# A change to a kernel

A Trainium2 kernel in Tile. Each change is traced through the code before it is run; then its result is given, and at the end why.

## The inputs

From the reference program:

~~~python
D_MODEL = 1024
BATCH = 1
SEQ = 256
DEPTH = 2
HEAD_DIM = 64
N_Q_A = 16
N_KV_A = 2
GROUP_A = N_Q_A // N_KV_A
WINDOW = 128
BLOCK = 128
N_H_B = 16
ROT_DIM = HEAD_DIM // 4
ROPE_THETA = 500000.0
D_FF = -(-8 * D_MODEL // (3 * 256)) * 256
N_MIXERS = 2
N_A = (DEPTH + 1) // 2
N_B = DEPTH // 2
QKV_A = (N_Q_A + 2 * N_KV_A) * HEAD_DIM
QKV_B = 3 * N_H_B * HEAD_DIM
EPS = 1e-6
DEPTH_2 = 1
D_MIX = D_MODEL
D_A = D_MIX // 2
D_B = D_MIX - D_A
N_HEADS_A = 8
HEAD_DIM_A = D_A // N_HEADS_A
N_GROUPS_B = 8
GROUP_DIM_B = D_B // N_GROUPS_B
CHUNK = 128
CONV_WIDTH = 31
D_IN = 2 * D_A + 2 * D_B
D_FF_2 = -(-8 * D_MODEL // (3 * 256)) * 256
N_MOD = 6
_drawn_inputs = setup_inputs
def setup_inputs(seed=0):
    out = dict(first_inputs(seed))
    for name, value in second_inputs(seed + 1).items():
        if name != "x":
            out[name + "_2"] = value
    return out
def setup_inputs(seed=0):
    import zlib
    import numpy as np
    out = dict(_drawn_inputs(seed))
    spreads = {}
    factors = {'ada_b': 3.793,
     'norm1_g': 4.121,
     'q_norm_a': 8.0,
     'k_norm_a': 8.0,
     'sinks_a': 6.178,
     'b_in_2': 6.057,
     'a_ln_g_2': 18.811,
     'a_ln_b_2': 43.473,
     'b_conv_b_2': 4.953,
     'b_gn_g_2': 7.866,
     'b_gn_b_2': 40.211,
     'out_norm_a_g_2': 3.547,
     'out_norm_b_g_2': 2.994,
     'a_spatial_b_2': 4.201,
     'norm2_g_2': 4.137,
     'ada_f_b_2': 2.717}
    for name, (base, spread) in spreads.items():
        noise = np.random.default_rng([zlib.crc32(name.encode()), seed]).standard_normal(out[name].shape)
        drawn = base * np.exp(spread * noise) if base else spread * noise
        out[name] = __import__('jax').numpy.asarray(drawn.astype(out[name].dtype))
    for name, factor in factors.items():
        out[name] = (out[name] * factor).astype(out[name].dtype)
    return out
~~~

## The kernel

This version passes the check below. Parts that the changes do not touch are left out, as marked.

~~~python
from contextlib import ExitStack
import numpy as np
import concourse.bass as bass
import concourse.tile as tile
from concourse import mybir
from concourse._compat import with_exitstack
F32 = mybir.dt.float32
F32R = mybir.dt.float32r
I32 = mybir.dt.int32
AF = mybir.ActivationFunctionType
ALU = mybir.AluOpType
PSUM = bass.MemoryType.PSUM
# ... lines 13 to 26 left out
W = ("w", "wo", "wq")
# ... lines 28 to 44 left out
def block_kernel(ctx: ExitStack, tc: tile.TileContext, T: dict, out: bass.AP):
# ... lines 46 to 49 left out
    raw_p = ctx.enter_context(tc.tile_pool(name="raw", bufs=NRAW))
    hl_p = ctx.enter_context(tc.tile_pool(name="hl", bufs=NHL))
    acc_p = ctx.enter_context(tc.tile_pool(name="accs", bufs=2))
# ... lines 53 to 56 left out
    held, adds, turns = [], [], []
# ... lines 58 to 69 left out
        if any(e[0] == tag for e in adds):
            flush_adds()
        cyc["i"] += 1
        cyc["used"][tag] = cyc["i"]
        cyc["tag"] = tag
        if hold:
            held.append(tag)
        return ps_p.tile([P, 512], F32, tag=f"ps{tag}", name=name)
    def accs(name):
        return [ps_p.tile([P, 2, 256], F32, tag=f"acc{b}", name=f"{name}{b}") for b in range(4)]
    items = []
    state = {"dma": 0, "prep": 0, "half": 0}
    ready = []
    def issue_dma():
        j = state["dma"]
        if j >= len(items):
            return
        state["dma"] += 1
        it = items[j]
        t = raw_p.tile([P, 2048], F32, tag="raw", name=f"raw{j}")
        v = t[:, :it["a"] * it["b"]].rearrange("p (a b) -> p a b", a=it["a"])
        if it["kind"] == "wo":
            for h, s in enumerate(it["src"]):
                sp.dma_start(v[64 * h:64 * h + 64], s)
        elif it["kind"] == "adaS":
            for g in range(2):
                sp.dma_start(t.rearrange("p (k g f) -> p k g f", k=8, g=2)[:, :, g], it["src"][:, :, g])
        else:
            sp.dma_start(v, it["src"])
        it["t"] = t
    def half(name):
        return (hl_p.tile([P, 1024], F32R, tag="hi", name="hi" + name),
                hl_p.tile([P, 1024], F32R, tag="lo", name="lo" + name))
    def split_w(hi, lo, src, later=None):
        if state.get("dve"):
            dve.tensor_copy(hi, src)
        else:
            act.activation(hi, src, AF.Copy)
        low = lambda: dve.tensor_tensor(lo, src, hi.bitcast(F32), op=ALU.subtract)
        low() if later is None else later.append(low)
    def prep_one(later=None, kinds=("adaS", "ada") + W):
        j = state["prep"]
        while j < state["dma"] and (items[j].get("done") or items[j]["kind"] not in kinds):
            j += 1
        if j >= state["dma"]:
            return None
        it = items[j]
        kind, t = it["kind"], it["t"]
        done = True
        assert kind not in W or len(ready) < NHL
        if kind == "wq":
            hi, lo = half(f"q{j}")
            for a in range(2):
                src = t[:, a * 512:(a + 1) * 512].rearrange("p (t d) -> p t d", d=64)
                oh, ol = (x.rearrange("p (t a d) -> p t a d", a=2, d=64)[:, :, a, :] for x in (hi, lo))
                split_w(oh, ol, src, later)
            hi2, lo2 = half(f"k{j}")
            split_w(hi2[:, :256], lo2[:, :256], t[:, D:1280], later)
            ready.append((hi, lo))
            ready.append((hi2, lo2))
        elif kind in W:
            h = state["half"]
            hi, lo = half(f"{j}_{h}")
            split_w(hi, lo, t[:, h * 1024:(h + 1) * 1024], later)
            ready.append(tuple(x.rearrange("p (a b) -> p a b", a=it["a"] // 2) for x in (hi, lo)))
            state["half"] = 1 - h
            done = h == 1
        else:
            it["run"](t)
        if done:
            finish(it, later)
        return kind
    def finish(it, later=None):
        it["done"] = True
        while state["prep"] < len(items) and items[state["prep"]].get("done"):
            state["prep"] += 1
            issue_dma() if later is None else later.append(issue_dma)
    def prep(n=3, on_dve=False):
        n = min(n, NHL - len(ready))
        state["dve"] = on_dve
        while n > 0:
            k = prep_one()
            if k is None:
                break
            n -= k in W
        state["dve"] = False
    def get():
        tick()
        while len(ready) < 2:
            if prep_one() is None:
                assert prep_one(kinds=("adap",)) is not None
        return ready.pop(0), ready.pop(0)
    def mm3(o, wh, wl, h, start, stop):
        hh, hl = h
        pe.matmul(o, wh, hh, start=start, stop=False, skip_group_check=True)
        pe.matmul(o, wh, hl, start=False, stop=False, skip_group_check=True)
        pe.matmul(o, wl, hh, start=False, stop=stop, skip_group_check=True)
    def wk(w, k, per, cols):
        hi, lo = w[k // per]
        return hi[:, k % per, cols], lo[:, k % per, cols]
    fillers = []
    def fill(n):
        for _ in range(min(n, len(fillers))):
            fillers.pop(0)()
    cst = const.tile([P, N_CONST], F32, name="cst")
    ident = cst[:, C_ID:C_ID + P]
    ropeP = cst[:, C_ROPE:C_ROPE + P]
    invf, eps, halfpi, eps64 = (cst[:, C_COL + i:C_COL + i + 1] for i in range(4))
    ones1k = const.tile([P, P], F32, name="ones1k")
    ones512 = const.tile([P, P], F32, name="ones512")
    bd64 = const.tile([P, P], F32, name="bd64")
    bd2 = const.tile([P, 2], F32, name="bd2")
    mask = tmp.tile([P, 3 * P], F32, tag="xs1", name="mask", bufs=1)
    stA = const.tile([P, P], F32, name="stA")
    stC = const.tile([P, P], F32, name="stC")
    colA = const.tile([P, P], F32, name="colA")
    colB = const.tile([P, P], F32, name="colB")
    colC = const.tile([P, P], F32, name="colC")
    colD = const.tile([P, P], F32, name="colD")
    def rows(ap):
        return ap.rearrange("(n p) -> n p", p=P)
    A0, A1, A2, A3, A5 = 0, 8, 16, 64, 80
    B0, B1, B2, B3, B4 = 0, 48, 96, 104, 112
    C0, C1, C2, C3, C4, C5, C6, C7 = 0, 16, 32, 36, 40, 44, 48, 52
    cond = const.tile([P, 16], F32, name="cond")
    bias_of = {"f0": colC[:, C0:C0 + 8], "f1": colC[:, C0 + 8:C0 + 16]}
    for g in range(6):
        bias_of[f"0{g}"] = colA[:, A2 + 8 * g:A2 + 8 * g + 8]
        bias_of[f"1{g}"] = colB[:, B0 + 8 * g:B0 + 8 * g + 8]
        bias_of[f"2{g}"] = colB[:, B1 + 8 * g:B1 + 8 * g + 8]
    groups, mods, open_groups, gtag = {}, {}, [], {}
    ones32 = const.tile([P, 32], F32, name="ones32")
    sel2 = const.tile([P, 2], F32, name="sel2")
    def mod(key):
        while key not in mods:
            if adds or turns:
                tick()
            elif fillers:
                fill(1)
            elif prep_one() is None:
                assert prep_one(kinds=("adap",)) is not None
        return mods[key]
    def columns(key, rows4):
        m = const.tile([P, 8], F32, name=f"mod_{key}")
        row = tmp.tile([P, 256], F32, tag="h32", name="adarow", bufs=4)
        act.activation(row, rows4[:, :256], AF.Copy)
        def turn():
            r = ps(f"cols_{key}")
            for h in range(2):
                pe.transpose(r[:, h * P:(h + 1) * P], row[:, h * P:(h + 1) * P], ident)
            def add():
                dve.tensor_tensor(m.rearrange("p (q h) -> p h q", h=2),
                                  r[:, :256].rearrange("p (h x) -> p h x", h=2)[:, :, 0:P:32],
                                  bias_of[key].rearrange("p (q h) -> p h q", h=2), op=ALU.add)
                mods[key] = m
            adds.append((cyc["tag"], add))
        turns.append([2, turn])
    def ada_item(key, src, col0, j, c0, kind):
        on_pe = kind == "adap"
        def run(t):
            if j == 0:
                if key in ("02", "03"):
                    groups[key] = ps_p.tile([P, 512], F32, tag="acc0", name=f"accp_{key}")
                elif on_pe:
                    groups[key] = ps(f"accp_{key}", hold=True)
                else:
                    while len(open_groups) > 1:
                        fill(1)
                    open_groups.append(key)
                    groups[key] = acc_p.tile([P, 1024], F32, tag="acc", name=f"acc_{key}")
            g = groups[key]
            for k in range(2):
                i = c0 + 2 * j + k
                tk = t[:, k * 1024:(k + 1) * 1024]
                if on_pe:
# ... lines 245 to 251 left out
            if j == 3 and on_pe:
# ... lines 253 to 256 left out
            elif j == 3:
                def reduce():
                    if key == "f0":
# ... lines 260 to 272 left out
            if j == 0 and on_pe and key not in ("02", "03"):
# ... lines 274 to 298 left out
    def adaS_run(kt):
        def run(t):
# ... lines 301 to 304 left out
                    q = 2 * (k % 2) + g
                    pe.matmul(pr[32 * q:32 * q + 32, :P], cond[:, k:k + 1].to_broadcast([P, 32]), w4[:, k, g * P:(g + 1) * P], start=(k < 2),
                              stop=(k > 5), skip_group_check=True)
            row = tmp.tile([P, P], F32, tag="adaS", name=f"adaS{kt}")
            act.activation(row, pr[:, :P], AF.Copy)
            def finish():
                pm = ps(f"adaSp{kt}")
                pe.matmul(pm[:, 0:2], row, sel2)
                m = tmp.tile([P, 3], F32, tag="adaSm", name=f"adaSm{kt}")
                dve.tensor_tensor(m[:, 0:2], pm[:, 0:2], colA[:, A2 + kt:A2 + kt + 9:8], op=ALU.add)
                dve.scalar_tensor_tensor(m[:, 2:3], m[:, 1:2], 1.0, colA[:, A3 + kt:A3 + kt + 1],
                                         op0=ALU.add, op1=ALU.mult)
                t = h_stage1(kt, m[:, 2:3], start_r["r"])
                h_stage2(kt, t, m[:, 0:1])
            start_r[kt] = finish
        return run
    def adaS_item(kt):
        return dict(kind="adaS", a=8, b=256, run=adaS_run(kt),
                    src=ada_w[0].rearrange("(k p) (g f) -> p k g f", p=P, f=D)[:, :, 0:2, kt * P:(kt + 1) * P])
    def wq_item(kt):
        return dict(kind="wq", a=1, b=1280, src=wqkv[kt * P:(kt + 1) * P, :].rearrange("p (a b) -> p a b", a=1))
    items += [adaS_item(0), wq_item(0), adaS_item(1)]
    for kt in range(1, KT):
        items.append(wq_item(kt))
        if kt + 1 < KT:
            items.append(adaS_item(kt + 1))
    def kp(w, c0, kind="w"):
        return dict(kind=kind, a=8, b=256, src=w[:, c0:c0 + 256].rearrange("(k p) n -> p k n", p=P))
    def rp(w, r):
        return dict(kind="w", a=2, b=1024, src=w[r * 256:(r + 1) * 256, :].rearrange("(k p) n -> p k n", p=P))
    seq = []
    wo = T["wo_a"][0]
    for j in range(4):
        seq.append(dict(kind="wo", a=2, b=1024,
                        src=[wo[o + j * P:o + (j + 1) * P, :].rearrange("(k p) n -> p k n", p=64) for o in (0, 512)]))
    def ffn_seq(wg, g0, wu, u0, wd):
        for i in range(NCH):
            seq.append(kp(wg, g0 + i * 256, "w" if i else "wr"))
            seq.append(kp(wu, u0 + i * 256))
            if i > 0:
                seq.append(rp(wd, i - 1))
        seq.append(rp(wd, NCH - 1))
    n_ffn0 = len(seq)
    ffn_seq(T["w_gate"][0], 0, T["w_up"][0], 0, T["w_down"][0])
    n_b1 = len(seq)
    for j in range(4):
        for part in range(3):
            seq.append(kp(T["wqkv_b"][0], part * D + j * 256, "w" if j + part else "wr"))
    for j in range(4):
        seq.append(rp(T["wo_b"][0], j))
    n_ffn1 = len(seq)
    ffn_seq(T["w_gate"][1], 0, T["w_up"][1], 0, T["w_down"][1])
    n_b2 = len(seq)
    for c0 in (1024, 1536, 1280, 1792, 512, 768, 0, 256):
        seq.append(kp(T["w_in_2"][0], c0, "wr" if c0 == 1024 else "w"))
    for j in (2, 3, 0, 1):
        seq.append(rp(T["w_out_2"][0], j))
    n_ffn2 = len(seq)
    wfi = T["w_ffn_in_2"][0]
    ffn_seq(wfi, 0, wfi, FF, T["w_ffn_out_2"][0])
    n_end = len(seq)
    plan = []
    def place(keys, at, kind="ada"):
        for i, pos in enumerate(at):
            key = keys[i // 4]
            if key[0] == "f":
                src, g, c0 = T["ada_f_w_2"], int(key[1]), 8
            elif key[0] == "2":
                src, g, c0 = T["ada_w_2"][0], int(key[1]), 8
            else:
                src, g, c0 = ada_w[int(key[0])], int(key[1]), 0
            plan.append((pos, ada_item(key, src, g * D, i % 4, c0, kind)))
    def spread(keys, lo, hi, kind="ada"):
        n = 4 * len(keys)
# ... lines 379 to 388 stand in the diff
        while pi < len(plan) and plan[pi][0] <= n:
            items.append(plan[pi][1])
            pi += 1
        items.append(s)
    assert pi == len(plan)
    xT = [res.tile([P, 2, 256], F32, tag=f"xT{b}", name=f"xT{b}") for b in range(4)]
    def xk(kt):
        return xT[kt // 2][:, kt % 2, :]
    nst = {}
    def resid_bank(b, acc, g):
        for i in range(2):
            n = 2 * b + i
            dve.scalar_tensor_tensor(xT[b][:, i], acc[b][:, i], g[:, n:n + 1], xT[b][:, i],
                                     op0=ALU.mult, op1=ALU.add)
        sq = tmp.tile([P, 2, 256], F32, tag="sq", name="sq")
        if b < 3:
            act.activation(sq, xT[b], AF.Square)
        else:
            for i in range(2):
                act.activation(sq[:, i], xT[b][:, i], AF.Square)
        if b == 2:
            s2 = tmp.tile([P, 2, 256], F32, tag="sqs", name="sqs", bufs=1)
            dve.tensor_tensor(s2, nst[0], nst[1], op=ALU.add)
            nst["s"] = s2
        elif b == 3:
            dve.tensor_tensor(nst["s"], nst["s"], nst[2], op=ALU.add)
            nst["l"] = sq
        nst[b] = sq
    def rstd_of(pm, shape, tag):
        r = tmp.tile(shape, F32, tag=tag, name=tag)
        act.activation(r, pm, AF.Ln, bias=eps)
        act.activation(r, r, AF.Exp, scale=-0.5)
        return r
    def on_pe(n=1):
        tick()
        for _ in range(n):
            prep_one(kinds=("adap",))
    def mean_sq(f1=1, f2=2):
        pm = ps("msq")
        fill(f1)
        for i, (t, j) in enumerate(((nst["s"], 0), (nst["s"], 1), (nst["l"], 0), (nst["l"], 1))):
            pe.matmul(pm[:, :256], ones1k, t[:, j], start=(i == 0), stop=(i == 3))
        r = rstd_of(pm[:, :256], [P, 256], "rstd")
        fill(f2)
        return r
    def norm_h(r, A, B):
        ts_ = {}
        for kt in range(KT + 1):
            if kt < KT:
                ts_[kt] = h_stage1(kt, A[:, kt:kt + 1], r)
            if kt > 0:
                h_stage2(kt - 1, ts_[kt - 1], B[:, kt - 1:kt])
    def scale_cols(name, sc, gain):
        a = const.tile([P, KT], F32, name=name)
        dve.scalar_tensor_tensor(a, sc, 1.0, gain, op0=ALU.add, op1=ALU.mult)
        return a
    def chunk_mm(o, w, kouter, ns=(0, 1)):
        order = ([(k, n) for k in range(KT) for n in range(2)] if kouter else
                 [(k, n) for n in ns for k in range(KT)])
        for k, n in order:
            mm3(o[:, n * 256:(n + 1) * 256], *wk(w, k, 4, slice(n * P, (n + 1) * P)), hh[k],
                k == 0 and (n == 0 or not kouter), k == KT - 1)
    def chunk_nat(o, w):
        for tb in range(2):
            t = slice(tb * P, tb * P + P)
            for k in range(KT):
                mm3(o[:, tb * 256:(tb + 1) * 256], hh[k][0][:, t], hh[k][1][:, t], wk(w, k, 4, slice(0, 256)),
                    k == 0, k == KT - 1)
    def chunk_down(acc, w, hs, first, last, tail):
        if not last:
            for k in range(2):
                for n in range(8):
                    mm3(acc[n // 2][:, n % 2], *wk(w, k, 1, slice(n * P, (n + 1) * P)), hs[k],
                        first and k == 0 and n % 2 == 0, False)
                if tail and k == 0:
                    tail(k)
        else:
            for b in range(4):
                for n in (2 * b, 2 * b + 1):
                    for k in range(2):
                        mm3(acc[b][:, n % 2], *wk(w, k, 1, slice(n * P, (n + 1) * P)), hs[k], False, k == 1)
                tail(b)
    def advance(acc, hs, order, gkey, skey, ckey, name, gain, first=False):
        act.preload_act_table_set(LNEXP)
        g, B = mod(gkey), mod(skey)
        A = scale_cols(name, mod(ckey), gain)
        prep(2)
        w = get()
        ax, sq = {}, {}
        def new_ax(b):
            ax[b] = res.tile([P, 2, 258], F32, tag=f"oh{b}", name=f"ax{b}")
            pool.tensor_copy(ax[b][:, :, 256:258], B[:, 2 * b:2 * b + 2, None].to_broadcast([P, 2, 2]))
        def scaled(b):
            for i in range(2):
                act.activation(ax[b][:, i, :256], xT[b][:, i], AF.Copy, scale=A[:, 2 * b + i:2 * b + i + 1])
        for b in order[:3]:
            new_ax(b)
        for j, b in enumerate(order):
            for n in (2 * b, 2 * b + 1):
                for k in range(2):
                    mm3(acc[b][:, n % 2], *wk(w, k, 1, slice(n * P, (n + 1) * P)), hs[k], first, k == 1)
            if j == 3:
                new_ax(b)
            for i in range(2):
                n = 2 * b + i
                dve.scalar_tensor_tensor(xT[b][:, i], acc[b][:, i], g[:, n:n + 1], xT[b][:, i],
                                         op0=ALU.mult, op1=ALU.add)
            sq[j] = tmp.tile([P, 2, 256], F32, tag="sq", name="sq")
            if j < 3:
                scaled(b)
                act.activation(sq[j], xT[b], AF.Square)
            else:
                for i in range(2):
                    act.activation(sq[j][:, i], xT[b][:, i], AF.Square)
                scaled(b)
            if j == 2:
                s2 = tmp.tile([P, 2, 256], F32, tag="sqs", name="sqs", bufs=1)
                dve.tensor_tensor(s2, sq[0], sq[1], op=ALU.add)
            elif j == 3:
                dve.tensor_tensor(s2, s2, sq[2], op=ALU.add)
        prep(2)
        it = next(x for x in items[state["prep"]:] if x["kind"] == "wr")
        wc = it["t"].rearrange("p (k n) -> p k n", k=KT)
        pp = [ps_p.tile([P, 512], F32, tag=f"acc{order[n]}", name=f"pa{n}") for n in range(2)]
        for b in order:
            for i in range(2):
                for n in range(2):
                    pe.matmul(pp[n][:, :258], wc[:, 2 * b + i, n * P:(n + 1) * P], ax[b][:, i],
                              start=b == order[0] and i == 0, stop=b == order[3] and i == 1, skip_group_check=True)
            if b == order[0]:
                at = order[0 if fillers else 1]
                fill(2)
            if b == at:
                pm = ps("msq")
                for i, t in enumerate((s2[:, 0], s2[:, 1], sq[3][:, 0], sq[3][:, 1])):
                    pe.matmul(pm[:, :256], ones1k, t, start=(i == 0), stop=(i == 3))
                r = rstd_of(pm[:, :256], [P, 256], "rstd")
        finish(it)
        norm_h(r, A, B)
        fill(2)
        return pp, r
    def evac(p, r):
        t = tmp.tile([P, 256], F32, tag="h32", name="pr", bufs=4)
        dve.tensor_tensor(t, p[:, :256], r, op=ALU.mult)
        c = tmp.tile([P, 1], F32, tag="pcol", name="pcol")
        dve.tensor_copy(c, p[:, 256:257])
        return t, c
    def ffn(start, hooks={}):
        pend = None
        for i in range(NCH):
            if i in hooks:
                hooks[i]()
            sg = res.tile([P, 512], F32, tag=f"oh{2 + i % 2}", name="sg")
            if i == 0:
                pp, r = start
                act.preload_act_table_set(SILU)
                for n in range(2):
                    t, c = evac(pp[n], r)
                    act.activation(sg[:, n * 256:(n + 1) * 256], t, AF.Silu, bias=c)
            else:
                w = get()
                pg = ps("pg")
                chunk_mm(pg, w, False)
                act.activation(sg, pg, AF.Silu)
            prep()
            w = get()
            pu = ps("pu")
            chunk_mm(pu, w, i == 0)
            m = res.tile([P, 2, 256], F32, tag=f"ol{2 + i % 2}", name="m")
            m2 = m.rearrange("p a b -> p (a b)")
            for n in range(2):
                s = slice(n * 256, n * 256 + 256)
                dve.tensor_tensor(m2[:, s], sg[:, s], pu[:, s], op=ALU.mult)
            mh = res.tile([P, 2, 256], F32R, tag=f"oh{i % 2}", name="mh")
            ml = res.tile([P, 2, 256], F32R, tag=f"ol{i % 2}", name="ml")
            split_w(mh, ml, m)
            prep()
            if i == 1:
                acc = accs("ff")
            if pend is not None:
                chunk_down(acc, get(), pend, i == 1, False, None)
                prep()
            pend = [(mh[:, k], ml[:, k]) for k in range(2)]
        return acc, pend
    with tc.manual_schedule():
        xn0 = [acc_p.tile([P, 1024], F32, tag="acc", name=f"xn{j}") for j in range(2)]
        act.dma_start(stA[A0:A0 + 8, :], rows(T["c"][0]))
        act.dma_start(stA[A1:A1 + 8, :], rows(T["c_2"][0]))
        act.preload_act_table_set(SILU)
        sp.dma_start(cst, T["const"])
        for j in range(2):
            sp.dma_start(xn0[j], T["x"][0, j * P:(j + 1) * P, :])
        issue_dma()
        sp.dma_start(stA[A2:A2 + 48, :], rows(T["ada_b"][0]))
        sp.dma_start(stA[A3:A3 + 16, :], T["norm1_g"].rearrange("l (n p) -> (l n) p", p=P))
        sp.dma_start(stA[A5:A5 + 16, :], T["norm2_g"].rearrange("l (n p) -> (l n) p", p=P))
        for _ in range(NRAW - 1):
# ... lines 586 to 607 left out
        for i in range(3):
            m = mask[:, i * P:(i + 1) * P]
            if i == 1:
                pool.affine_select(m, m, pattern=[[1, P]], compare_op=ALU.is_gt, fill=NEG, base=0, channel_multiplier=-1)
            else:
                pool.affine_select(m, m, pattern=[[-1, P]], compare_op=ALU.is_ge, fill=NEG, base=0, channel_multiplier=1)
# ... lines 614 to 653 left out
        prep_one()
# ... lines 655 to 662 left out
        prep_one(later)
# ... lines 664 to 666 left out
        prep_one()
# ... lines 668 to 670 left out
        for kt in range(KT):
# ... lines 672 to 675 left out
            if kt + 1 < KT:
                start_r[kt + 1]()
                prep_one()
# ... lines 679 to 681 left out
            if kt + 2 < KT:
                prep_one()
# ... lines 684 to 746 left out
        on_pe()
# ... lines 748 to 822 left out
        def stage_tr(t):
            _, _, sms = stat.pop(t)
# ... lines 825 to 858 left out
        def run_wo(n):
            for _ in range(min(n, len(wo_q))):
                wo_q.pop(0)()
        on_pe(2)
# ... lines 863 to 865 left out
        for t in range(10):
# ... lines 867 to 874 left out
            if 3 < t < 8:
                prep_one(kinds=("ada",))
            if t < 3:
                on_pe()
# ... lines 879 to 896 left out
            for what in order[t]:
                if what == "a":
                    on_pe()
                else:
                    prep_one(later, W)
                    prep_one(later, W)
            if t == 6:
                for st, col, n in ((stB, colB, 120), (stD, colD, 124)):
                    pt = ps("stBt")
                    pe.transpose(pt[:, :n], st[:n, :], ident[:n, :n])
                    dve.tensor_copy(col[:, :n], pt[:, :n])
        while later:
            later.pop(0)()
        run_wo(99)
        start = advance(yacc, [oA[6], oA[7]], (0, 1, 2, 3), "02", "03", "04", "A2_0", colA[:, A5:A5 + 8])
        start = advance(*ffn(start), (1, 2, 3, 0), "05", "10", "11", "A1_1", colA[:, A3 + 8:A3 + 16])
        identr = tmp.tile([P, P], F32R, tag="adaS", name="identr")
        act.activation(identr, ident, AF.Copy)
        gen = tmp.tile([P, 3 * P], F32, tag="xs1", name="gen", bufs=1)
        smask = tmp.tile([P, 3 * P], F32R, tag="pt1", name="smask")
        pool.memset(gen, 0.0)
        for c in (0, 256):
            pool.affine_select(gen[:, c:c + P], gen[:, c:c + P], pattern=[[1, P]], compare_op=ALU.is_gt,
                               fill=-2.0 ** 100, base=0, channel_multiplier=-1)
        act.activation(smask, gen, AF.Copy)
        gen = tmp.tile([P, 3 * P], F32, tag="xs1", name="gen2", bufs=1)
        pool.memset(gen, -1.0)
        pool.affine_select(gen[:, 0:P], gen[:, 0:P], pattern=[[-1, P]], compare_op=ALU.is_ge, fill=0.0, base=0,
                           channel_multiplier=1)
        tri = tmp.tile([P, 2 * P], F32R, tag="pt1", name="tri")
        act.activation(tri, gen[:, 0:2 * P], AF.Copy)
        ntri, nones = tri[:, 0:P], tri[:, P:2 * P]
        oB = [None] * 8
        def group_steps(g, qg, kg, vg, zalloc):
            st = {}
            def s1(h):
                def f():
                    zt = st["z", h] = zalloc(h)
                    sl = slice((h % 2) * 64, (h % 2) * 64 + 64)
                    q, k = qg[:, h // 2], kg[:, h // 2]
                    pe.matmul(zt[:, 0:256], k[sl, 0:P], q[sl, :], start=True, stop=False, skip_group_check=True)
                    pe.matmul(zt[:, 256:384], k[sl, P:256], q[sl, P:256], start=False, stop=False, skip_group_check=True)
                    pe.matmul(zt[:, 0:384], identr, smask, start=False, stop=False, skip_group_check=True)
                    az = tmp.tile([P, 384], F32, tag="az", name="az", bufs=3)
                    act.activation(az, zt[:, :384], AF.Abs)
                    act.activation(az, az, AF.Exp, scale=-1.0)
                    act.activation(az, az, AF.Ln, bias=1.0)
                    dve.scalar_tensor_tensor(az, zt[:, :384], 0.0, az, op0=ALU.max, op1=ALU.add)
                    sh = tmp.tile([P, 384], F32R, tag="spl", name="sph", bufs=3)
                    sl_ = tmp.tile([P, 384], F32R, tag="spll", name="spll", bufs=2)
                    split_w(sh, sl_, az)
                    st["sp", h] = (sh, sl_)
                return f
            def s2(h):
                def f():
                    zt = st["z", h]
                    for i, s in enumerate(st["sp", h]):
                        pe.matmul(zt[:, :384], ntri, s, start=False, stop=False, skip_group_check=True)
                        pe.matmul(zt[:, P:256], nones, s[:, 256:384], start=False, stop=(i == 1), skip_group_check=True)
                    am = tmp.tile([P, 384], F32, tag="am", name="am", bufs=3)
                    act.activation(am, zt[:, :384], AF.Exp)
                    st["am", h] = am
                return f
            def s3(h):
                def f():
                    if h % 2 == 0:
                        st["po"] = ps("pob")
                    po, am = st["po"], st["am", h]
                    sl = slice((h % 2) * 64, (h % 2) * 64 + 64)
                    cs = slice(h * 64, h * 64 + 64)
                    pe.matmul(po[sl, :256], vg[:, 0, cs], am[:, 0:256], start=True, stop=False, skip_group_check=True)
                    pe.matmul(po[sl, P:256], vg[:, 1, cs], am[:, 256:384], start=False, stop=True, skip_group_check=True)
                    if h % 2 == 1:
                        t = 2 * g + h // 2
                        hi, lo = new_o(t)
                        act.activation(hi, po[:, :256], AF.Copy)
                        dve.tensor_tensor(lo, po[:, :256], hi.bitcast(F32), op=ALU.subtract)
                        oB[t] = (hi, lo)
                return f
            return [s1(0), s1(1), s2(0), s2(1), s1(2), s1(3), s3(0), s3(1), s2(2), s2(3), s3(2), s3(3)]
        def zacc(h):
            return ps_p.tile([P, 512], F32, tag=f"acc{h}", name="zacc")
        steps = []
        def run_steps(n):
            for _ in range(min(n, len(steps))):
                steps.pop(0)()
        for g in range(4):
            run_steps(2)
            qg = tmp.tile([P, 2, 256], F32, tag="qg", name="qg")
            if g == 0:
                for n in range(2):
                    t, c = evac(start[0][n], start[1])
                    act.activation(qg[:, n], t, AF.Identity, bias=c)
                    act.activation(qg[:, n], qg[:, n], AF.Copy, scale=0.125)
            else:
                w = get()
                pq = ps("pq")
                chunk_mm(pq, w, False)
                act.activation(qg.rearrange("p a b -> p (a b)"), pq, AF.Copy, scale=0.125)
            prep()
            run_steps(4)
            if g > 0:
                on_pe()
            w = get()
            pk = ps("pk")
            chunk_mm(pk, w, g == 0)
            kg = tmp.tile([P, 2, 256], F32, tag="kg", name="kg")
            act.activation(kg.rearrange("p a b -> p (a b)"), pk, AF.Copy)
            prep()
            run_steps(4)
            if g > 0:
                on_pe()
            w = get()
            pvv = ps("pvv")
            chunk_nat(pvv, w)
            vg = tmp.tile([P, 2, 256], F32, tag="vg", name="vg")
            act.activation(vg.rearrange("p a b -> p (a b)"), pvv, AF.Copy)
            run_steps(2)
            prep()
            on_pe(2)
            steps = group_steps(g, qg, kg, vg, (lambda h: ps("zps")) if g == 3 else zacc)
        acc = accs("yb")
        run_steps(2)
        for j in range(3):
            chunk_down(acc, get(), [oB[2 * j], oB[2 * j + 1]], j == 0, False, (lambda k: run_steps(2)) if j == 2 else None)
            run_steps(4 if j < 2 else 0)
            prep()
            on_pe()
        start = advance(acc, [oB[6], oB[7]], (0, 1, 2, 3), "12", "13", "14", "A2_1", colA[:, A5 + 8:A5 + 16])
        ypad = [tmp.tile([P, 30 + S], F32, tag=("az", "az", "az", "spl")[i], name=f"yp{i}", bufs=3) for i in range(4)]
        for i in range(4):
            pool.memset(ypad[i][:, 0:30], 0.0)
        wsT = res.tile([P, 8, P], F32, tag="wsT", name="wsT")
        bsT = tmp.tile([P, 4, P], F32, tag="vg", name="bsT")
        brow = [tmp.tile([P, 512], F32, tag="kg" if i < 2 else "vg", name=f"brow{i}") for i in range(3)]
        wsn = []
        def spatial_load():
            wsn[:] = [tmp.tile([P, 4, P], F32, tag=f"qR{i}", name=f"wsn{i}", bufs=1) for i in range(2)]
            for i in range(2):
                pool.dma_start(wsn[i], T["a_spatial_w_2"][0, 4 * i:4 * i + 4].rearrange("h t s -> t h s"))
            for h in range(8):
                pool.dma_start(bsT[(h % 2) * 64:(h % 2) * 64 + 64, h // 2, :], T["a_spatial_b_2"][0, h].partition_broadcast(64))
            pool.dma_start(brow[0], T["b_in_2"][0, 512:1024].partition_broadcast(P))
            pool.dma_start(brow[1], T["a_ln_g_2"][0].partition_broadcast(P))
            pool.dma_start(brow[2], T["a_ln_b_2"][0].partition_broadcast(P))
        def spatial_turn():
            for h2 in range(2):
                pw = ps("pw")
                for i in range(4):
                    pe.transpose(pw[:, i * P:(i + 1) * P], wsn[h2][:, i, :], ident)
                act.activation(wsT[:, 4 * h2:4 * h2 + 4].rearrange("p a b -> p (a b)"), pw, AF.Copy)
                pool.affine_select(wsT[:, 4 * h2:4 * h2 + 4], wsT[:, 4 * h2:4 * h2 + 4], pattern=[[0, 4], [1, P]],
                                   compare_op=ALU.is_ge, fill=0.0, base=0, channel_multiplier=-1)
        end = ffn(start, {1: spatial_load, 4: spatial_turn})
        start = advance(*end, (1, 2, 3, 0), "15", "20", "21", "A1_2", colB[:, B2:B2 + 8])
        act.preload_act_table_set(SIGM)
        conv_q = []
        yc = [tmp.tile([P, 2, 256], F32, tag=f"yc{i}", name=f"yc{i}", bufs=1) for i in range(2)]
        def ycv(i):
            return yc[i // 2][:, i % 2]
        def taps(n):
            for _ in range(min(n, len(conv_q))):
                i, j = conv_q.pop(0)
                w = colD[:, 4 * j + i:4 * j + i + 1]
                src = ypad[i][:, j:j + S]
                if j == 0:
                    dve.tensor_scalar(ycv(i), src, w, colC[:, C2 + i:C2 + i + 1], op0=ALU.mult, op1=ALU.add)
                else:
                    dve.scalar_tensor_tensor(ycv(i), src, w, ycv(i), op0=ALU.mult, op1=ALU.add)
        def conv_pe(i, mid):
            pc = ps("pc")
            for j in range(31):
                dt, nb = (("rp0", 1), ("adaS", 2), ("rp1", 1), ("adaS", 2), ("rp2", 1))[j % 5]
                dg = tmp.tile([P, P], F32, tag=dt, name="dg", bufs=nb)
                w = colD[:, 4 * j + i:4 * j + i + 1]
                if j > 14 and j % 2 == 1:
                    act.activation(dg, ident, AF.Copy, scale=w)
                else:
                    pool.tensor_scalar(dg, ident, w, 0.0, op0=ALU.mult, op1=ALU.add)
                pe.matmul(pc[:, :256], dg, ypad[i][:, j:j + S], start=(j == 0), stop=(j == 30))
                if j == 12:
                    mid()
                if j % 4 == 2:
                    prep(1)
                taps(1)
            return pc
        def conv_out(i, pc):
            act.activation(ycv(i), pc[:, :256], AF.Identity, bias=colC[:, C2 + i:C2 + i + 1])
        def binc(c):
            return colC[:, C1 + c:C1 + c + 1]
        for j in range(2):
            if j == 0:
                vals = []
                for n in range(2):
                    t, c = evac(start[0][n], start[1])
                    dve.tensor_tensor(c, c, binc(8 + n), op=ALU.add)
                    vals.append((t, c))
            else:
                w = get()
                pval = ps("pval")
                chunk_mm(pval, w, False)
                vals = [(pval[:, n * 256:(n + 1) * 256], binc(10 + n)) for n in range(2)]
            prep()
            taps(4)
            w = get()
# ... lines 1102 to 1113 left out
            prep()
            taps(4)
        v2 = [acc_p.tile([P, 512], F32, tag="acc", name=f"v2{i}") for i in range(2)]
# ... lines 1117 to 1119 left out
        for j in range(2):
# ... lines 1121 to 1132 left out
            prep(1)
# ... lines 1134 to 1158 left out
        def norm_sum(src, before=None):
# ... lines 1160 to 1185 left out
        prep(1)
        for j in range(2):
            gn2(j, gq[j])
        prep(1, True)
# ... lines 1190 to 1212 left out
        prep(1, True)
# ... lines 1214 to 1220 left out
        prep(1)
# ... lines 1222 to 1226 left out
        acc = accs("yo")
        chunk_down(acc, get(), [oB[0], oB[1]], True, False, None)
        def other_half(k):
            if k == 0:
                pm = norm_sum(ya)
                prep(1)
# ... lines 1233 to 1235 left out
        prep()
        chunk_down(acc, get(), [oB[4], oB[5]], False, False, None)
        prep()
# ... lines 1239 to 1242 left out
        acc, pend = ffn(start, {8: lambda: fill(1), 10: lambda: fill(1)})
        act.preload_act_table_set(LNEXP)
        g = mod("25")
        A = scale_cols("A_f", mod("f1"), colB[:, B4:B4 + 8])
        mod("f0")
# ... lines 1248 to 1250 left out
        ob = [acc_p.tile([P, 1024], F32, tag="acc", name=f"ob{j}") for j in range(2)]
# ... lines 1252 to 1262 left out
        for b in range(4):
# ... lines 1264 to 1278 left out
            if b == 2:
                s2 = tmp.tile([P, 2, 256], F32, tag="sqs", name="sqs", bufs=1)
                dve.tensor_tensor(s2, sq[0], sq[1], op=ALU.add)
# ... lines 1282 to 1284 left out
        square_sum(s2, True, False)
# ... lines 1286 to 1319 left out
~~~

## The check

Each version is built for the chip and then run in the instruction-level simulator with its race detector on. The run must end, and the outputs must be finite and agree with the reference within bounds. A version can fail by a data race, a semaphore race, a deadlock, NaN or inf, wrong values, a read of memory that it has not written, or a refusal by the build. The simulator fills memory that was never written with NaN and refuses most reads of bytes that still belong to an earlier tile. Tile gives a tile its slot at its first write; tiles of one tag take their slots in the order in which the code first writes them, while other ready work may be reordered; a deadlock over slots is found when the kernel is built.

## Change 1, to the kernel above

~~~diff
--- before.py
+++ after.py
@@ -379,10 +379,11 @@
         place(keys, [lo + (hi - lo) * (i + 0.5) / n for i in range(n)], kind)
     place(["02", "03"], [0] * 8, "adap")
     place(["04"], (1, 2, 2, 3))
-    spread(["05", "10", "11", "12", "13"], n_ffn0 + 2, n_b1 - 5)
-    place(["14", "15", "20", "21"], [n_b1 + i for i in (3, 3, 4, 5, 6, 6, 7, 8, 9, 9, 10, 11, 12, 12, 13, 14)], "adap")
-    spread(["22", "23", "24", "25"], n_ffn1 + 3, n_b2 - 4)
-    spread(["f1", "f0"], n_ffn2 + 3, n_end - 9)
+    spread(["05", "10", "11"], n_ffn0 + 2, n_b1 - 8)
+    spread(["12", "13", "14"], n_b1 + 3, n_ffn1 - 4)
+    spread(["15", "20", "21", "22"], n_ffn1 + 3, n_b2 - 4)
+    spread(["23", "24"], n_b2 + 2, n_ffn2 - 4)
+    spread(["25", "f1", "f0"], n_ffn2 + 3, n_end - 9)
     plan.sort(key=lambda e: e[0])
     pi = 0
     for n, s in enumerate(seq):
~~~

### Trace

1. The diff is one hunk in the placement plan, five `spread` calls for three placements.
 - 05, 10, 11 stay `ada`, in layer 0's FFN, ending at `n_b1 - 8`.
 - 12, 13 move, and 14 changes from `adap` to `ada`, into `n_b1 + 3 .. n_ffn1 - 4`.
 - 15, 20, 21 change from `adap` to `ada` and join 22 in `n_ffn1 + 3 .. n_b2 - 4`.
 - 23, 24 move into `n_b2 + 2 .. n_ffn2 - 4`, inside the last mixer.
 - 25 joins f1, f0.
 Touched: `raw` order, the SBUF tag `acc` of `acc_p` (bufs=2), `open_groups`, `fillers`, and the PSUM tiles held by `adap` groups.

2. Is every key still placed, once, before its use? The old set is 02–05, 10–15, 20–25, f0, f1, and the new set is the same. 12–14 end before `n_ffn1 - 4` and the advance at `n_ffn1` asks for them; 15, 20, 21 end before `n_b2 - 4`; 23 and 24 end before `n_ffn2 - 4`; 25 and f0 are asked for after the last FFN. `assert pi == len(plan)` holds because all positions stay below `n_end`. `bias_of` has an entry for every key, so no new operand appears.

3. Does `on_pe()` in the second mixer misbehave with no `adap` item left? It calls `prep_one(kinds=("adap",))`, whose scan reaches `state["dma"]` and returns None, which `on_pe` ignores. `get` and `mod` assert on an `adap` item only when default kinds give nothing; with `ada` in the default kinds, fewer items are skipped than before. No stall arises there.

4. Can `while len(open_groups) > 1: fill(1)` spin with empty fillers? `place` gives each key four consecutive items, so a third group opens only after two groups have reached j == 3. Where the reduction is queued stands in left-out lines; the `reduce` closure plus `fill` in `mod` indicate `fillers`. In the layer 1 mixer the sequence 12, 13, 14 with two slots is then legal: opening 14 runs 12's reduction first. No other `acc` tile is visible between `xn0` and that stretch.

5. Now 23 and 24. `n_ffn2 = n_b2 + 12`, so the range is `n_b2 + 2 .. n_b2 + 8`, step 0.75: offsets 2.375, 3.125, 3.875, 4.625 for 23, then 5.375, 6.125, 6.875, 7.625 for 24. By `plan[pi][0] <= n`, 23's j=0 goes before weight +3, j=1 and j=2 before +4, j=3 before +5; 24's j=0 goes before +6.

6. Which weights does the mixer use when? Columns are 1024 (`wr`), 1536, 1280, 1792, 512, 768, 0, 256. The first loop takes +1, +2, +3. Then comes `v2 = [acc_p.tile([P, 512], F32, tag="acc", name=f"v2{i}") for i in range(2)]`, with +4 and +5 being columns 512..1023, to which `brow[0]` belongs. Weight +4 is ready only after j=0, 1, 2 of group 23 ran in program order, so `acc_23` is first written before either `v2` tile.

7. Are the slots enough? Tag `acc` has two. `acc_23` takes one, `v20` the other, and `v21` must wait until one is released. Is `acc_23` released by then? Its release waits for its reduction. Opening 24 does not force that: with 23 alone open, `len(open_groups) > 1` is false. Among the visible mixer calls are `prep`, `taps` and `get`; none calls `fill` except through opening a third group. The advance into the mixer has `fill(2)` twice, but 23's j=3 lies beyond +4, so its reduction is not queued then. The visible later consumer is the next `mod("22")`, `mod("23")` work, after the mixer.

8. Could `v20` be freed early instead? Two tiles split by index with 512 columns each match 256 tokens by the 512 columns of two weight chunks, so both are probably written for each chunk and live together. Either way 24's tile would need a third slot while 23 stays open. In the old plan 22–25 ended before `n_b2 - 4`, and the fills in `advance` could empty their tiles before `v2`.

9. Does reordering rescue it? The code sits in `tc.manual_schedule()`, and the reduction of 23 follows mixer output that depends on `v2`: `v21` waits for the reduction, while the reduction is issued behind work needing `v21`. Most of lines 1117–1158 are left out, and a `fill` there could break the cycle; none is printed.

10. Weighing: placement, keys and operands close. The one open fault is the two-slot tag `acc` shared by group 23, group 24 and both `v2` tiles, a slot cycle found at build. No race or wrong value precedes it. The forecast is a deadlock, with the hidden mixer lines as the main doubt.

Verdict before the run: it deadlocks (chance of passing: 19 in 100).

### Result

The version deadlocked.

~~~text
DeadlockException: Deadlock detected!
Tile v20_8073 (needed by I-8127, InstTensorTensor from kernel.py::1126) is waiting for a slot of tag 'acc' of pool 'accs' (bufs=2); all of that tag's slots are held by acc_23_7742, acc_24_8060.
Tile raw170_8133 (needed by I-8134, InstDMACopy from kernel.py::98) is waiting for a slot of tag 'raw' of pool 'raw' (bufs=5); all of that tag's slots are held by raw165_7918, raw166_7984, raw167_7988, raw168_8058, raw169_8063.
If the tiles on a line above must be live at the same time, raise bufs= for their tag or give some of them another tag.
  line 1317, in kernel: with tile.TileContext(nc) as tc:
~~~

## Trying a fix

Step 10 found it: `acc_23_7742` and `acc_24_8060` hold both slots of `acc` (bufs=2) where `v20_8073` is first written, for I-8127. The `raw170` line likely follows from that stall. Only the `spread(["23", "24"], ...)` line is at fault; both keys must precede the mixer.

~~~diff
--- before.py
+++ after.py
@@ -382,6 +382,5 @@
     spread(["05", "10", "11"], n_ffn0 + 2, n_b1 - 8)
     spread(["12", "13", "14"], n_b1 + 3, n_ffn1 - 4)
-    spread(["15", "20", "21", "22"], n_ffn1 + 3, n_b2 - 4)
-    spread(["23", "24"], n_b2 + 2, n_ffn2 - 4)
+    spread(["15", "20", "21", "22", "23", "24"], n_ffn1 + 3, n_b2 - 4)
     spread(["25", "f1", "f0"], n_ffn2 + 3, n_end - 9)
     plan.sort(key=lambda e: e[0])
~~~

All 24 items of six keys fit the 26 weight positions from `n_ffn1 + 3` to `n_b2 - 4` in layer 1's FFN. Opening 24 drains 22, and the two `fill(2)` calls of `advance` can queue the reductions of 23 and 24 before `v2`, as the passing version did for its last two keys. 25 stays late and closes before f0 opens. The risks are denser reductions against `raw`, `h32` or PSUM slots, and hidden lines; all look small. Chance of passing: 85 in 100.

The patched version passed the check.

The run confirms that taking groups 23 and 24 out of the last mixer cures the deadlock; the patched version was not run on a chip. It gives up their placement in that mixer, and keeps the rest of the change. "must precede the mixer" is too strong: another `acc_p` tag for `v2` would also separate them, if SBUF space allows. "can queue the reductions" should say that `fill(2)` runs queued ones. That, and "Opening 24 drains 22", rest on left-out queuing lines.

## Why change 1 failed

The rule comes from the message: a tile of a tag waits until one of its `bufs` slots is released. Opening the second group released nothing, because `while len(open_groups) > 1` runs no filler with only one group open. The releasing work likely comes later in issue order than the `v2` write; the queuing lines are left out. Before the change, the plan ended groups 22 to 25 at `n_b2 - 4`, which protected `v2`.

On a chip. The build stops while the instructions are being ordered, so no program exists and nothing reaches a chip.

The trace in hindsight. Step 7 decided it, by testing the two slots of `acc` against a reduction not yet issued.

Its pair is wrong: "`acc_23` takes one, `v20` the other, and `v21` must wait" is false, since `acc_24` held the other slot and `v20` waited. Step 8's "24's tile would need a third slot" fails likewise: it held the second. Step 9's "`v21` waits for the reduction" should name `v20`. Step 1's "three placements" is four: three `spread` calls and one `place`.

The positions in step 5, 2.375 to 7.625 by 0.75, recount correctly. Step 7 also calls `mod("22")` and `mod("23")` work visible, but no such call is printed; the first `mod` call printed after the mixer is `mod("25")`. Steps 4, 7, 8 and 9 rested on left-out lines for the queued reductions, the later `mod` calls and the use of `v2`. The result settles step 9's doubt: no hidden `fill` released a slot in time. The patched version passed with no group placed in the mixer.

To carry over. When accumulation groups are moved to another stretch of a kernel, list every other tile of their pool tag used there, and count the groups that look-ahead `prep` calls can open before the next reduction is issued.
